# A change to a kernel

A Trainium2 kernel in Tile. Each change is traced through the code before it is run; then its result is given, and at the end why.

## The inputs

From the reference program:

~~~python
D_MODEL = 1024
BATCH = 1
SEQ = 512
DEPTH = 2
CHUNK = 64
EPS = 1e-6
ROPE_BASE = 10000.0
RET_HEADS = 4
RET_DIM = 128
RET_VDIM = 128
ATT_HEADS = 8
ATT_DIM = 64
ATT_LEFT_CHUNKS = 8
REL_CLIP = 128
REL_SIZE = CHUNK - 1 + REL_CLIP + 1
SB_HEADS = 16
SB_DIM = 64
SB_BLOCK = 128
N_EXPERTS = 16
N_GROUPS = 4
TOP_K = 2
D_EXPERT = 512
N_EVEN = (DEPTH + 1) // 2
N_ODD = DEPTH // 2
RET_W = RET_HEADS * RET_DIM
RET_VW = RET_HEADS * RET_VDIM
ATT_W = ATT_HEADS * ATT_DIM
EVEN_IN = 2 * RET_W + 2 * RET_VW + 3 * ATT_W
EVEN_MIX = RET_VW + ATT_W
EVEN_SPLITS = (RET_W, 2 * RET_W, 2 * RET_W + RET_VW, 2 * RET_W + 2 * RET_VW,
               2 * RET_W + 2 * RET_VW + ATT_W, 2 * RET_W + 2 * RET_VW + 2 * ATT_W)
SB_W = SB_HEADS * SB_DIM
ODD_IN = 3 * SB_W
kernel_name = "hybrid_retention_chunkattn_stickbreaking_grouped_moe"
_drawn_inputs = setup_inputs
def setup_inputs(seed: int = 0) -> dict:
    key = jax.random.key(seed)
    ks = jax.random.split(key, 20)
    def nrm(k, shape, s):
        return jax.random.normal(k, shape, jnp.float32) * s
    return {
        "x": nrm(ks[0], (BATCH, SEQ, D_MODEL), 1.0),
        "c": nrm(ks[1], (BATCH, D_MODEL), 1.0),
        "ada_w": nrm(ks[2], (DEPTH, D_MODEL, 6 * D_MODEL), 0.5 * D_MODEL ** -0.5),
        "ada_b": nrm(ks[3], (DEPTH, 6 * D_MODEL), 0.02),
        "norm1_g": 1.0 + nrm(ks[4], (DEPTH, D_MODEL), 0.02),
        "norm2_g": 1.0 + nrm(ks[5], (DEPTH, D_MODEL), 0.02),
        "even_w_in": nrm(ks[6], (N_EVEN, D_MODEL, EVEN_IN), D_MODEL ** -0.5),
        "even_w_out": nrm(ks[7], (N_EVEN, EVEN_MIX, D_MODEL), EVEN_MIX ** -0.5),
        "att_q_norm_g": 1.0 + nrm(ks[8], (N_EVEN, ATT_DIM), 0.02),
        "att_k_norm_g": 1.0 + nrm(ks[9], (N_EVEN, ATT_DIM), 0.02),
        "att_rel_bias": nrm(ks[10], (N_EVEN, ATT_HEADS, REL_SIZE), 0.2),
        "odd_w_in": nrm(ks[11], (N_ODD, D_MODEL, ODD_IN), D_MODEL ** -0.5),
        "odd_w_out": nrm(ks[12], (N_ODD, SB_W, D_MODEL), SB_W ** -0.5),
        "router_w": nrm(ks[13], (D_MODEL, N_EXPERTS), D_MODEL ** -0.5),
        "router_b": nrm(ks[14], (N_EXPERTS,), 0.01),
        "exp_w_gate": nrm(ks[15], (DEPTH, N_EXPERTS, D_MODEL, D_EXPERT), D_MODEL ** -0.5),
        "exp_w_up": nrm(ks[16], (DEPTH, N_EXPERTS, D_MODEL, D_EXPERT), D_MODEL ** -0.5),
        "exp_w_down": nrm(ks[17], (DEPTH, N_EXPERTS, D_EXPERT, D_MODEL), D_EXPERT ** -0.5),
    }
def setup_inputs(seed=0):
    import zlib
    import numpy as np
    out = dict(_drawn_inputs(seed))
    spreads = {}
    factors = {'norm1_g': 2.99, 'att_q_norm_g': 8.0, 'att_k_norm_g': 6.861, 'att_rel_bias': 4.237}
    for name, (base, spread) in spreads.items():
        noise = np.random.default_rng([zlib.crc32(name.encode()), seed]).standard_normal(out[name].shape)
        drawn = base * np.exp(spread * noise) if base else spread * noise
        out[name] = __import__('jax').numpy.asarray(drawn.astype(out[name].dtype))
    for name, factor in factors.items():
        out[name] = (out[name] * factor).astype(out[name].dtype)
    return out
~~~

## The kernel

This version passes the check below. Parts that the changes do not touch are left out, as marked.

~~~python
import numpy as np
import concourse.bass as bass
import concourse.bacc as bacc
import concourse.tile as tile
from concourse import mybir
from concourse.bass_utils import run_bass_kernel_spmd
from concourse.masks import make_identity
F32 = mybir.dt.float32
F32R = mybir.dt.float32r
BF = mybir.dt.bfloat16
I32 = mybir.dt.int32
AF = mybir.ActivationFunctionType
ALU = mybir.AluOpType
AX = mybir.AxisListType
# ... lines 15 to 18 left out
NK = 8
NE = 16
# ... lines 21 to 23 left out
NX = 7
NS = 3
NU = 3
LP = NE - NS - 1
NL = 2 + NX
PP = True
NQ = (slice(0, 2), slice(2, 3), slice(3, 4))
OB = 2
# ... lines 32 to 38 stand in the diff
HU = (3,)
XG = 2
BA = ((), ())
MA = 1
MB = 1
XA = ((0,), ())
RG = {1: (0, 1), 3: (2, 3)}
# ... lines 46 to 48 left out
UM = 10
HB = 3
FO = (False, False)
ADV = ((0, 1), (0, 2), (1, 0), (1, 1), (1, 2))
FA = (0, 0, 4, 4)
FE = (0.5, 0.5)
FP = 0
QE = ("A", "A", "A")
HD = 2
# ... lines 58 to 64 stand in the diff
        self.tc, self.nc, self.a, self.taps = tc, tc.nc, a, taps or {}
        self.n = 0
        self.jobs = iter(())
    def nm(self, s):
        self.n += 1
        return f"{s}_{self.n}"
    def tap(self, name, dst, src):
        if name in self.taps:
            self.nc.sync.dma_start(dst(self.taps[name]), src)
    def rsqrt(self, pool, ssum, n, N, tag, more=None):
# ... lines 75 to 77 left out
        if more is None:
            nc.vector.tensor_scalar(m, ssum, N * EPS, None, ALU.add)
        else:
            nc.vector.scalar_tensor_tensor(m, ssum, N * EPS, more, ALU.add, ALU.add)
        nc.vector.tensor_scalar(y, m.bitcast(I32), -0.5, float(0x5F3759DF + ((N.bit_length() - 1) << 22)), ALU.mult, ALU.add)
        nc.vector.tensor_scalar(hh, m, -0.5 / N, None, ALU.mult)
        yf = y.bitcast(F32)
        for _ in range(3):
# ... lines 86 to 94 left out
    def split(self, raw, pool=None, tags=("wh", "wl")):
# ... lines 96 to 98 left out
        nc.vector.tensor_tensor(l, raw, h.bitcast(F32), ALU.subtract)
        return h, l
    def wload(self, src, pool=None, tag="w", t=None):
        if t is None:
            t = (pool or self.ring).tile([128, 1024], F32, tag=tag, name=self.nm("w"))
        sh = src.shape
        dst = t
        if len(sh) == 3:
            dst = t.rearrange("p (k n) -> p k n", k=sh[1])
        self.nc.sync.dma_start(dst, src)
        return t
    def ada_bias(self, v):
        t = self.adap.tile([128, 512], F32, tag="adab", name=self.nm("adab"))
        (self.nc.sync if QA else self.nc.gpsimd).dma_start(t, v[:, None, :].to_broadcast([4, 32, 512]))
        return t
    def ada_first(self, l, qt):
        nc, a = self.nc, self.a
        if qt == 0:
            self.A1[l], self.B1[l] = (self.cst.tile([128, 8], F32, name=f"{n}{l}") for n in ("sc", "sh"))
# ... lines 118 to 132 left out
        sh, sc = self.B1[l][:, ks], self.A1[l][:, ks]
        nc.vector.tensor_tensor(sc, v[:, 1], bT[:, 1], ALU.add)
        nc.vector.scalar_tensor_tensor(sc, sc, 1.0, self.n1g[:, l, ks], ALU.add, ALU.mult)
        nc.vector.tensor_tensor(sh, v[:, 0], bT[:, 0], ALU.add)
    def ada_jobs(self, l, q, dve=False):
# ... lines 138 to 177 left out
        sh = self.cst.tile([128, 2, 4], F32, name=f"sh{l}{q}")
# ... lines 179 to 234 left out
    def proj(self, hT, w, col, mode, pre=(), fill=True, korder=(0, 1, 2, 3)):
        nc = self.nc
        ps = [self.mm.tile([128, 512], F32, tag="mm", name=self.nm("mm")) for _ in range(4)]
        for n, kp in enumerate(korder):
            raw = pre[kp] if kp < len(pre) else self.pslab(w, col, kp)
            wh, wl = self.split(raw)
            for kk in range(2):
                k = kp * 2 + kk
                first, last = n + kk == 0, n == 3 and kk == 1
# ... lines 244 to 254 left out
    def even(self, xsrc):
# ... lines 256 to 264 left out
        self.jobs = self.all_jobs()
# ... lines 266 to 298 left out
        for p in range(4):
            pTs, hs = [], []
            for hh in range(2):
# ... lines 302 to 304 left out
                hs.append((bt, self.sp.tile([128, 1280], F32, tag="s", name=self.nm("s")),
# ... lines 306 to 419 left out
    def outproj(self, l, mix, w, xsrc, dst, korder):
# ... lines 421 to 442 left out
        self.early = [self.u1.tile([128, 1024], F32, tag="u1", name=self.nm("we")) for _ in range(EU)]
# ... lines 444 to 447 left out
        def add(t, ps, half):
# ... lines 449 to 458 left out
            xt = self.xap.tile([128, 4, 128], F32, tag="xt", name=self.nm("xt"), bufs=2)
# ... lines 460 to 470 left out
        W = []
# ... lines 472 to 516 left out
        self.yt, self.g2, self.xg = xs[2], xs[3], xs[0:XG]
# ... lines 518 to 532 left out
    def odd(self, xsrc):
# ... lines 534 to 537 left out
        self.jobs = self.all_jobs()
        mix = []
        off = [0, 129, 386, 771]
        W = 1284
# ... lines 542 to 613 left out
    def gate(self, ts, lp, r, lb):
        nc, sm, n, t0 = self.nc, self.gt, len(ts), ts[0]
        T = lambda shape, tag, dt=F32, **k: sm.tile(shape, dt, tag=tag, name=self.nm(tag), **k)
        if t0 == 0:
            X = lambda shape, tag, dt=F32: self.xt.tile(shape, dt, tag=tag, name=self.nm(tag))
# ... lines 619 to 621 left out
        G = self.g
# ... lines 623 to 630 left out
        sh = [128, n * 4, 4, 4]
# ... lines 632 to 634 left out
        nc.vector.tensor_tensor(gt, vj, vi, ALU.is_gt)
        nc.vector.tensor_tensor(eq, eq, self.low[:, None, :, :].to_broadcast(sh), ALU.mult)
        nc.vector.tensor_tensor(gt, gt, eq, ALU.add)
        rank, is2 = T([128, n * 4, 4], "rank"), T([128, n * 4, 4], "is2")
        nc.vector.tensor_reduce(rank, gt, AX.X, ALU.add)
        nc.vector.scalar_tensor_tensor(is2, rank, 1.5, sel, ALU.is_lt, ALU.mult)
        gs, gm, gm2, fb = T([128, n, 4], "gs"), T([128, n], "gm"), T([128, n], "gm2"), T([128, n, 4], "fb")
        nc.vector.tensor_reduce(gs.rearrange("p t g -> p (t g)"), is2, AX.X, ALU.add)
        nc.vector.tensor_reduce(gm, gs, AX.X, ALU.max)
        if n == 1:
            nc.vector.scalar_tensor_tensor(gs[:, 0], gs[:, 0], gm, self.first, ALU.is_equal, ALU.mult)
            nc.vector.tensor_reduce(gm2, gs, AX.X, ALU.max)
            nc.vector.tensor_scalar(fb[:, 0], gs[:, 0], gm2, None, ALU.is_equal)
        else:
            nc.vector.tensor_tensor(gs, gs, gm[:, :, None].to_broadcast([128, n, 4]), ALU.is_equal)
            nc.vector.tensor_tensor(gs, gs, self.first[:, None, :].to_broadcast([128, n, 4]), ALU.mult)
            nc.vector.tensor_reduce(gm2, gs, AX.X, ALU.max)
            nc.vector.tensor_tensor(fb, gs, gm2[:, :, None].to_broadcast([128, n, 4]), ALU.is_equal)
        rk3 = rank.rearrange("p (t g) j -> p t g j", t=n)
        for i in range(n):
            fbb = fb[:, i, :, None].to_broadcast([128, 4, 4])
            for k in range(2):
                nc.vector.scalar_tensor_tensor(C[:, i, k].rearrange("p (g j) -> p g j", g=4), rk3[:, i], float(k), fbb,
                                               ALU.is_equal, ALU.mult)
# ... lines 659 to 665 left out
        tmp, hi = T(s4, "tmp"), T([128, n, 2], "hi")
        nc.vector.tensor_tensor(tmp, C, self.io128[:, None, None, 0:16].to_broadcast(s4), ALU.mult)
        nc.vector.tensor_reduce(hi, tmp, AX.X, ALU.add)
        tmp2, w, rs = T(s4, "tmp2"), G["w"][:, tr], T([128, n], "rs")
        nc.vector.tensor_tensor(tmp2, C, sc[:, :, None, :].to_broadcast(s4), ALU.mult)
        nc.vector.tensor_reduce(w, tmp2, AX.X, ALU.add)
        nc.vector.tensor_tensor(rs, w[:, :, 0], w[:, :, 1], ALU.add)
        nc.vector.reciprocal(rs, rs)
        nc.vector.tensor_tensor(w, w, rs[:, :, None].to_broadcast([128, n, 2]), ALU.mult)
        mk, R = T([128, n, 2, NE], "mk"), T([128, n, 2, 2, NE], "R")
        nc.vector.tensor_tensor(mk, self.io128[:, None, None, 0:NE].to_broadcast([128, n, 2, NE]),
                                hi[:, :, :, None].to_broadcast([128, n, 2, NE]), ALU.is_equal)
        nc.vector.tensor_tensor(R[:, :, :, 0], mk, self.tok1[:, tr, None, None].to_broadcast([128, n, 2, NE]), ALU.mult)
        nc.vector.tensor_tensor(R[:, :, :, 1], mk, w[:, :, :, None].to_broadcast([128, n, 2, NE]), ALU.mult)
        tmp3, lo = T(s4, "tmp3"), T([128, n, 2], "lo")
        nc.vector.tensor_tensor(tmp3, C, pp[:, :, None, :].to_broadcast(s4), ALU.mult)
        nc.vector.tensor_reduce(lo, tmp3, AX.X, ALU.add)
        pi = self.aux.tile([128, 2, NE], F32, tag="aux", name=self.nm("inv"))
        for t in ts:
            for k in range(2):
                oh = T([128, 128], "oh", bufs=OB)
                nc.vector.tensor_scalar(oh, self.io128, lo[:, t - t0, k:k + 1], None, ALU.is_equal)
# ... lines 688 to 694 left out
    def gate_idx(self):
        return self.indices(self.g["sl"], NE, "", self.gt)
    def indices(self, sl, n, sfx, pool, gidx=None):
# ... lines 698 to 700 left out
        f1 = pool.tile([128, n], F32, tag="f1", name=self.nm("f1"))
        if gidx is None:
            gidx = self.rt.tile([128, n], I32, tag="gidx" + sfx, name=self.nm("gidx"))
        nc.vector.tensor_scalar(z, tk, 0.5, None, ALU.is_lt)
        nc.vector.scalar_tensor_tensor(f1, z, 4096.0, tk, ALU.mult, ALU.add)
        self.last_dve = nc.vector.tensor_scalar(gidx, f1, -1.0, None, ALU.add)
        return gidx, sl
    def counts(self, l):
        nc, sm, G = self.nc, self.xt, self.g
        T = lambda shape, tag, dt=F32: sm.tile(shape, dt, tag=tag, name=self.nm(tag))
        R = lambda shape, tag, dt: self.rt.tile(shape, dt, tag=tag, name=self.nm(tag))
        pc = self.logp.tile([128, 16], F32, tag="log", name=self.nm("cnt"))
        for t in range(NT):
            nc.tensor.matmul(pc, self.ones, G["Cb"][:, t, :], start=(t == 0), stop=(t == 3))
# ... lines 715 to 746 stand in the diff
        nc.vector.tensor_tensor(Pm, pe[:, None, NS:].to_broadcast(sh), self.io128[:, 0:M, None].to_broadcast(sh), ALU.is_equal)
        nc.vector.tensor_tensor(big[0:1, 0], Pm[0:1], self.io128[0:1, None, NS:NE].to_broadcast([1, M, M]), ALU.mult)
        nc.vector.tensor_reduce(pf, big[0:1, 0], AX.X, ALU.add)
        nc.vector.tensor_copy(self.perm, pf)
        (nc.gpsimd if PP else nc.vector).tensor_tensor(big, Pm[:, None, :, :].to_broadcast(s4),
# ... lines 752 to 758 stand in the diff
        ex, cum, xo, own = (T([128, 16], i) for i in ("ex", "cum", "xo", "own"))
        nc.vector.tensor_scalar(ex, n_e, 128.5, None, ALU.is_gt)
        nc.vector.scalar_tensor_tensor(ex, n_e, 256.5, ex, ALU.is_gt, ALU.add)
        nc.vector.scalar_tensor_tensor(ex, n_e, 384.5, ex, ALU.is_gt, ALU.add)
        nc.vector.tensor_scalar(own, pe, LP - 2.0, 32.0, ALU.is_equal, ALU.mult)
        nc.vector.tensor_tensor(own, own, n_e, ALU.add)
        nc.vector.tensor_scalar(own, own, 192.5, None, ALU.is_lt)
        nc.vector.scalar_tensor_tensor(own, pe, LP - NU + 0.5, own, ALU.is_gt, ALU.mult)
        nc.vector.scalar_tensor_tensor(own, pe, float(LP), own, ALU.is_equal, ALU.max)
        nc.vector.tensor_tensor(ex, ex, own, ALU.subtract)
        nc.vector.tensor_scalar(ex, ex, 0.0, None, ALU.max)
# ... lines 770 to 783 stand in the diff
        nc.vector.scalar_tensor_tensor(qq, pos, 383.5, qq, ALU.is_gt, ALU.add)
        nc.vector.tensor_tensor(qa, qq, xo[:, None, :].to_broadcast([128, 4, 16]), ALU.add)
        z, d, li, up = T([128, 4, 16], "z2"), T([128, 4, 16], "d2"), T([128, 16], "li"), T([128, 16], "up")
        nc.vector.tensor_scalar(li, pe, -1.0 - LP, -2.0, ALU.add, ALU.max)
        nc.vector.tensor_scalar(up, pe, LP - 2.0, 64.0, ALU.is_equal, ALU.mult)
        s3 = [128, 4, 16]
        nc.vector.scalar_tensor_tensor(z, qq, 1.0, own[:, None, :].to_broadcast(s3), ALU.is_equal, ALU.mult)
        nc.vector.tensor_tensor(d, li[:, None, :].to_broadcast(s3), qa, ALU.subtract)
        nc.vector.tensor_tensor(d, d, z, ALU.mult)
        nc.vector.tensor_tensor(qa, qa, d, ALU.add)
        nc.vector.tensor_tensor(z, z, up[:, None, :].to_broadcast(s3), ALU.mult)
        nc.vector.scalar_tensor_tensor(qa, qq, 0.5, qa, ALU.is_gt, ALU.mult)
        lo = T([128, 4, 16], "xlo")
        nc.vector.scalar_tensor_tensor(lo, qq, -128.0, pos, ALU.mult, ALU.add)
        nc.vector.tensor_tensor(lo, lo, z, ALU.add)
        tmp, v = T([128, 4, 2, 16], "xtmp"), T([128, 2, 4, 2], "xv")
        for i, src in ((0, qa), (1, lo)):
            nc.vector.tensor_tensor(tmp, G["C"], src[:, :, None, :].to_broadcast([128, 4, 2, 16]), ALU.mult)
            nc.vector.tensor_reduce(v[:, i], tmp, AX.X, ALU.add)
        px = self.logp.tile([128, 2 * NL], F32, tag="log", name=self.nm("xinv"))
        R = T([128, 4, 2, 2, NL], "xR")
        for t in range(NT):
            yield
            for k in range(2):
                for i, val in ((0, self.tok1[:, t:t + 1]), (1, G["w"][:, t, k:k + 1])):
                    nc.vector.tensor_scalar(R[:, t, k, i], self.lists, v[:, 0, t, k:k + 1], val,
                                            ALU.is_equal, ALU.mult)
                oh = sm.tile([128, 128], F32, tag="oh", name=self.nm("oh"), bufs=2)
                nc.vector.tensor_scalar(oh, self.io128, v[:, 1, t, k:k + 1], None, ALU.is_equal)
                nc.tensor.matmul(px, oh, R[:, t, k].rearrange("p a n -> p (a n)"), start=(t + k == 0),
                                 stop=(t == 3 and k == 1))
# ... lines 815 to 820 stand in the diff
        order = []
        for r, tg, n in rings:
            order += [(r, tg)] * n
        wi, si = [0], [0]
        def spool():
            si[0] += 1
            return self.wsp2 if si[0] % (HB + HD) >= HB else self.wsp
        def slab(src, t=None):
            if t is not None:
                return self.wload(src, t=t)
            r, tg = order[wi[0] % len(order)]
            wi[0] += 1
            t = early[tg].pop(0) if early.get(tg) else r.tile([128, 1024], F32, tag=tg, name=self.nm("w"))
            return self.wload(src, t=t)
        def load(e, dyn=False, tiles=(None,) * 8, part=2, sel=range(8)):
            es = bass.ds(e, 1) if dyn else slice(e, e + 1)
            gu = [a[w][l, es].rearrange("a k p n -> p (a k) n") for w in ("w_gate", "w_up")]
            dn = a["w_down"][l, es].rearrange("a f n -> (a f) n")
            GU, Dn = [], []
            if part != 1:
                GU = [slab(gu[i % 2][:, i // 2, :], t) for i, t in zip(sel, tiles)]
            if part != 0:
                Dn = [slab(dn[f * 128:(f + 1) * 128, :], tiles[f]) for f in range(4)]
            return GU[0::2], GU[1::2], Dn
        def col(c):
            tabs, i = (base, c) if c < NS else (self.placed, c - NS) if c < NE else ((self.ovt[2], self.ovt[1]), c - NE)
            return tabs[0][:, i:i + 1], tabs[1][:, 1, i:i + 1]
        def gather(c, X, n=128):
            nc.gpsimd.indirect_dma_start(out=X[0:n], out_offset=None, in_=self.hbuf[0:S, :],
                                         in_offset=bass.IndirectOffsetOnAxis(ap=col(c)[0][0:n], axis=0),
                                         bounds_check=S - 1, oob_is_err=False)
            return X
        early = dict(u1=self.early, u=[self.u.tile([128, 1024], F32, tag="u", name=self.nm("we")) for _ in range(UM - 3)])
        fix = [self.u.tile([128, 2, 4, 128], F32R, tag="u", name=self.nm("fix")) for _ in range(3)]
        fewT = m.tile([128, 16, 64], F32, tag="fewT", name=self.nm("fewT"), bufs=1)
        def turn(src, n, tag, tiles, raw):
            full = {}
            for g in range(n // 4):
# ... lines 859 to 870 left out
                nc.vector.tensor_tensor(H[:, 1, a:b], pt[:, a:b], H[:, 0, a:b].bitcast(F32), ALU.subtract)
            return tiles, full
        def xT(X, mode=BA):
            return turn(X, 8, "xT", fix[0:2], [2 * kp + i for kp in mode[0] for i in range(2)])
        def act(c, pg, pu, he=None):
            if he is None:
                he = m.tile([128, 512], F32, tag="he", name=self.nm("he"), bufs=1)
            nc.scalar.activation(he, pg, AF.Silu)
            nc.vector.scalar_tensor_tensor(he, pu, col(c)[1], he, ALU.mult, ALU.mult)
            return he
        def scatter(y, idx):
            nc.gpsimd.indirect_dma_start(out=dst[:, :], out_offset=bass.IndirectOffsetOnAxis(ap=idx, axis=0),
                                         in_=y, in_offset=None, bounds_check=S - 1, oob_is_err=False, compute_op=ALU.add)
        def finish(c, pd, y=None):
            y = self.yt if y is None else y
            for h in range(2):
                s = slice(h * 512, (h + 1) * 512)
                nc.vector.tensor_tensor(y[:, s], pd[h], self.g2[:, s], ALU.mult)
            scatter(y, col(c)[0])
        def bank(tag="mm"):
            return self.mm.tile([128, 512], F32, tag="mm", name=self.nm("mo"))
        def stageA(c, XT, G, U, mid=None, more=None, he=None):
            XT, full = XT
            pg, pu = bank(), bank()
            t = None
            for kp in range(4):
                if kp == MA and mid:
                    t = mid()
                if 2 * kp not in full:
                    gh, gl = self.split(G[kp], spool())
                    uh, ul = self.split(U[kp], spool())
                if more and kp == 0:
                    more.turn()
                for kk in range(2):
                    k = kp * 2 + kk
                    s = slice(kk * 512, (kk + 1) * 512)
                    st, sp = (k == 0), (k == NK - 1)
                    if k in full:
                        nc.tensor.matmul(pg, full[k], G[kp][:, s], start=st, stop=sp)
                        nc.tensor.matmul(pu, full[k], U[kp][:, s], start=st, stop=sp)
                        continue
                    xh, xl = XT[k // 4][:, 0, k % 4, :], XT[k // 4][:, 1, k % 4, :]
                    nc.tensor.matmul(pg, xh, gh[:, s], start=st, stop=False)
                    nc.tensor.matmul(pg, xh, gl[:, s], start=False, stop=False)
                    nc.tensor.matmul(pu, xh, uh[:, s], start=st, stop=False)
                    nc.tensor.matmul(pu, xh, ul[:, s], start=False, stop=False)
                    nc.tensor.matmul(pg, xl, gh[:, s], start=False, stop=sp)
                    nc.tensor.matmul(pu, xl, uh[:, s], start=False, stop=sp)
                    if more:
                        more.a(k, (gh[:, s], gl[:, s]), (uh[:, s], ul[:, s]))
            he = act(c, pg, pu, he)
            if more:
                more.act()
            return he, t
        def heT(he, mode=BA, f=2):
            return turn(he, 4, "heT", fix[f:f + 1], mode[1])
        def stageB(c, ht, Dn, mid=None, at=MB, more=None, yo=None):
            (t,), full = ht
            pd = [bank(), bank()]
            r, parts = None, []
            for f in range(4):
                if f == at and mid:
                    r = mid()
                st, sp = f == 0, f == 3
                if f in full:
                    tri = ((full[f], Dn[f]),)
                else:
                    dh, dl = self.split(Dn[f], spool())
                    tri = ((t[:, 0, f], dh), (t[:, 0, f], dl), (t[:, 1, f], dh))
                for i, (x, y) in enumerate(tri):
                    for h in range(2):
                        nc.tensor.matmul(pd[h], x, y[:, h * 512:(h + 1) * 512], start=(st and i == 0),
                                         stop=(sp and i == len(tri) - 1))
                if more:
                    parts.append((f, dh, dl))
            finish(c, pd, yo)
            if more:
                more.b(parts)
                more.end()
            return r
        def slot(dt=F32, shape=(128, 1024)):
            r, tg = order[wi[0] % len(order)]
# ... lines 953 to 964 stand in the diff
                for k in range(m):
                    nc.tensor.transpose(pt[:, k, :], src[:, k * 128:(k + 1) * 128], self.ident[u.o, u.o])
                nc.scalar.copy(dst, pt)
            def turn(u):
                u.turned(u.X, 8, u.xt)
            def turn2(u):
                u.turned(u.he, 4, u.ht)
            def beside(u, ps, x, ys, st, sp):
                w, k = 8 * u.n, 64 // u.n
                for i, r in enumerate(u.at):
                    nc.tensor.matmul(ps[r, 0:w], x, ys[i // k][:, (i % k) * w:(i % k + 1) * w], start=st, stop=sp,
                                     tile_position=(0, r.start))
            def a(u, G, U, mid=None):
                ps, t = bank(), None
                for kp in range(4):
                    if kp == MA and mid:
                        t = mid()
                    for kk in range(2):
                        k, s = kp * 2 + kk, slice(kk * 512, (kk + 1) * 512)
                        u.beside(ps, u.xt[:, k], (U[kp][:, s], G[kp][:, s]), k == 0, k == NK - 1)
                w, h = 8 * u.n, len(u.at) // 2
                for i in range(h):
                    s = slice(i * w, (i + 1) * w)
                    nc.scalar.activation(u.he[:, s], ps[u.at[h + i], 0:w], AF.Silu)
                    nc.vector.scalar_tensor_tensor(u.he[:, s], ps[u.at[i], 0:w], u.w[u.o], u.he[:, s], ALU.mult, ALU.mult)
                return t
            def b(u, Dn, mid=None):
                pd, t = bank(), None
                for f in range(4):
                    if f == MB and mid:
                        t = mid()
                    u.beside(pd, u.ht[:, f], (Dn[f][:, 0:512], Dn[f][:, 512:1024]), f == 0, f == 3)
# ... lines 997 to 1004 stand in the diff
                u.c, u.X, u.he = c, X, X[:, 0:512]
                u.xt = xt
            def turn(u):
                turn(u.X, 8, "xT", u.xt, [])
            def banks(u):
                u.p = [self.logp.tile([128, 512], F32, tag="log", name=self.nm("uo")),
                       self.aux.tile([128, 512], F32, tag="aux", name=self.nm("uo"))]
            def a(u, k, g, up):
                if k == 0:
                    u.banks()
                for i, (x, j) in enumerate(((0, 0), (0, 1), (1, 0))):
                    for p, y in zip(u.p, (g[j], up[j])):
                        nc.tensor.matmul(p, u.xt[k // 4][:, x, k % 4, :], y, start=(k == 0 and i == 0),
                                         stop=(k == NK - 1 and i == 2))
            def act(u):
                act(u.c, *u.p, u.he)
            def turn2(u):
                u.ht = u.xt[0]
                turn(u.he, 4, "heT", [u.ht], [])
            def b(u, parts):
                u.banks()
                for q in range(2):
                    for f, dh, dl in parts:
                        for i, (x, y) in enumerate(((0, dh), (0, dl), (1, dh))):
                            nc.tensor.matmul(u.p[q], u.ht[:, x, f, :], y[:, q * 512:(q + 1) * 512],
                                             start=(f == 0 and i == 0), stop=(f == 3 and i == 2))
            def end(u):
                finish(u.c, u.p, u.X)
        def get(p, c, n=128):
            return gather(c, self.xg[p % XG], n)
        X0, X1 = get(0, 0), get(1, 1)
        W, held = {}, []
        for e in range(3):
            W[e] = load(e, part=0, sel=range(min(8, HO - wi[0])))[:2]
            held += [x for y in zip(*W[e]) for x in y] + W[e][0][len(W[e][1]):]
            if e == 1:
                D0 = load(0, part=1)[2]
# ... lines 1042 to 1055 stand in the diff
            ti, lv, more = [0], v % 10 // 2, v % 2
            seq = [0, 1, 2] + [NS + r for r in PL[lv]]
            at = {c: p for p, c in enumerate(seq)}
# ... lines 1059 to 1070 stand in the diff
            def which(p):
                return (seq[p], False) if p < NS else (place(seq[p]), True)
            def loadW(p):
                Ws[p] = load(*which(p), nxt(8), 0)[:2]
            jobs = {}
# ... lines 1076 to 1082 stand in the diff
                    return None
                if p in few:
                    job(p).turn()
                    return None
                return xT(Xs[p])
            def turnH(p):
                if p in few:
                    job(p).turn2()
                    return None
                r = heT(he, BA, 2 if p < NE - 1 else 1)
# ... lines 1093 to 1095 left out
            def A(p, XT, mid):
                un = units.get(p)
                if p in few:
                    return job(p).a(*Ws[p], mid)
                full = un if isinstance(un, Full) else None
                _, t = stageA(seq[p], XT, *Ws[p], mid, full, he)
# ... lines 1102 to 1105 left out
            def B(p, ht, mid):
                if p in few:
# ... lines 1108 to 1110 left out
                y = self.xg[(p - 1) % XG] if p == NE - 1 else None
                r = stageB(seq[p], ht, Ds[p], mid, MB, full, y)
                if un and not full:
                    un.b(Ds[p])
                return r
            A(0, turnX(0), None)
            self.places()
            XT = turnX(1)
# ... lines 1119 to 1125 stand in the diff
                if e + 1 < NE:
                    h = A(e + 1, XT, lambda: turnH(e))
                    Ds[e + 1] = load(*which(e + 1), nxt(4), 1)[2]
                if e + 3 < NE:
                    loadW(e + 3)
                if e == 0:
                    nc.sync.dma_start(self.g2, g2.partition_broadcast(128))
                if e < NE - 2:
                    Xs[e + 2] = get(e + 2, seq[e + 2], few.get(e + 2, 128))
                if e == 5 and more:
                    for i in (1, 0):
                        nc.gpsimd.memset(xtra[i], 0.0)
                        gather(NE + i, xtra[i])
                    units[at[NE - 1]] = Full(NE, xtra[0], sp)
                    units[at[NE - 2]] = Few(64, NE + 1, xtra[1], 0)
                    units[at[NE - 3]] = Few(32, NE + 1, xtra[1], 64, idx=self.ovt[3])
                if e < NE - 2:
                    XT = B(e, h, lambda: turnX(e + 2))
                elif e == NE - 2:
# ... lines 1145 to 1184 stand in the diff
    N = Net(tc, a, taps)
    with ExitStack() as es:
        P = lambda name, bufs, **k: es.enter_context(tc.tile_pool(name=name, bufs=bufs, **k))
        N.cst = cst = P("cst", 1)
        N.sm = P("sm", 2)
        N.rt = P("rt", 1)
        N.ring = P("ring", RW)
        N.u = P("um", UM)
        N.u1 = P("u1", 8)
        dram = P("dram", 1, space=bass.MemoryType.DRAM)
        N.mod = mod = dram.tile([2, 6144], F32, name="mod")
        xbuf = dram.tile([S, D], F32, name="xbuf")
        N.hbuf = dram.tile([S, D], F32, name="hbuf")
        out = a["out"]
        N.ident = cst.tile([128, 128], F32, name="ident")
        make_identity(nc, N.ident)
        c = cst.tile([128, 8], F32, name="c")
        nc.sync.dma_start(c, a["c"])
        N.cs = cs = cst.tile([128, 8], F32, name="cs")
        N.ones32 = cst.tile([128, 32], F32, name="ones32")
        nc.gpsimd.memset(N.ones32, 1.0)
        nc.scalar.activation(cs, c, AF.Silu)
        N.crep = cst.tile([128, 8, 32], F32, name="crep")
        nc.vector.tensor_copy(N.crep, cs[:, :, None].to_broadcast([128, 8, 32]))
        N.n1g = cst.tile([128, 2, 8], F32, name="n1g")
        nc.gpsimd.dma_start(N.n1g, a["n1g"])
        N.n2g = cst.tile([128, 2, 8], F32, name="n2g")
        nc.gpsimd.dma_start(N.n2g, a["n2gT"])
        N.bT = cst.tile([128, 16], F32, name="bT")
        nc.gpsimd.dma_start(N.bT, a["ada_bT"])
        N.qkg = cst.tile([128, 2], F32, name="qkg")
        nc.gpsimd.dma_start(N.qkg, a["qkg"])
        nc.vector.tensor_scalar(N.qkg[:, 0:1], N.qkg[:, 0:1], 0.125, None, ALU.mult)
        N.rw = cst.tile([128, 8, 16], F32, name="rw")
        nc.gpsimd.dma_start(N.rw, a["router_w"].rearrange("(k p) e -> p k e", p=128))
        N.rb = cst.tile([128, 16], F32, name="rb")
        nc.gpsimd.dma_start(N.rb, a["router_b"].partition_broadcast(128))
        N.io128 = cst.tile([128, 128], F32, name="io128")
        nc.gpsimd.iota(N.io128, [[1, 128]], base=0, channel_multiplier=0, allow_small_or_imprecise_dtypes=True)
        N.tok1 = cst.tile([128, 4], F32, name="tok1")
        nc.gpsimd.iota(N.tok1, [[128, 4]], base=1, channel_multiplier=1, allow_small_or_imprecise_dtypes=True)
        N.zero16 = cst.tile([128, 16], F32, name="zero16")
        nc.gpsimd.memset(N.zero16, 0.0)
        N.ties = cst.tile([128, NE - NS], F32, name="ties")
        nc.gpsimd.iota(N.ties, [[1, NE - NS]], base=0, channel_multiplier=0, allow_small_or_imprecise_dtypes=True)
        nc.vector.tensor_scalar(N.ties, N.ties, 1.0 / 32, None, ALU.mult)
        N.lists = cst.tile([128, NL], F32, name="lists")
# ... lines 1232 to 1239 stand in the diff
        N.low = cst.tile([128, 4, 4], F32, name="low")
        nc.gpsimd.memset(N.low, 0.0)
        for i in range(1, 4):
            nc.gpsimd.memset(N.low[:, i, 0:i], 1.0)
        N.ones = cst.tile([128, 128], BF, name="ones")
        nc.gpsimd.memset(N.ones, 1.0)
        N.tri = cst.tile([128, 128], BF, name="tri")
        nc.gpsimd.affine_select(N.tri, N.ones, [[1, 128]], ALU.is_gt, 0.0, base=0, channel_multiplier=-1)
        N.identb = cst.tile([128, 128], BF, name="identb")
        make_identity(nc, N.identb)
        N.maskb = cst.tile([128, 128], BF, name="maskb")
        nc.gpsimd.memset(N.maskb, 0.0)
        nc.gpsimd.affine_select(N.maskb, N.maskb, [[-1, 128]], ALU.is_gt, NEG, base=0, channel_multiplier=1)
        N.A1, N.B1, N.B2 = [None] * 2, [None] * 2, [None] * 2
        def front(l):
            xs, dst = (a["x"], xbuf) if l == 0 else (xbuf, out)
            ep, er = ExitStack(), ExitStack()
            def P2(st, name, bufs, **k):
                return st.enter_context(tc.tile_pool(name=f"{name}{l}", bufs=bufs, reuse_waits="tile", **k))
# ... lines 1259 to 1266 left out
            def jobs():
                for ll, q in ((0, 1), (0, 2), (1, 0)) if l == 0 else ((1, 1), (1, 2)):
                    yield from N.ada_jobs(ll, q, (ll, q) in ADV)
            N.all_jobs = jobs
            N.sp = P2(er, "sp", 2, side="right")
# ... lines 1272 to 1290 left out
            N.xt = P2(eb, "xt", 1, side="right")
# ... lines 1292 to 1307 left out
def prep(inp):
# ... lines 1309 to 1311 left out
    r["c"] = f(f(inp["c"])[0].reshape(8, 128).T)
# ... lines 1313 to 1316 left out
    r["ada_bT"] = f(r["ada_b"][0, 0:2048].reshape(16, 128).T)
# ... lines 1318 to 1338 left out
    same, later = (m // 64) == (n // 64), (n // 64) > (m // 64)
# ... lines 1340 to 1352 left out
~~~

## The check

Each version is built for the chip and then run in the instruction-level simulator with its race detector on. The run must end, and the outputs must be finite and agree with the reference within bounds. A version can fail by a data race, a semaphore race, a deadlock, NaN or inf, wrong values, a read of memory that it has not written, or a refusal by the build. The simulator fills memory that was never written with NaN and refuses most reads of bytes that still belong to an earlier tile. Tile gives a tile its slot at its first write; tiles of one tag take their slots in the order in which the code first writes them, while other ready work may be reordered; a deadlock over slots is found when the kernel is built.

## Change 1, to the kernel above

~~~diff
--- before.py
+++ after.py
@@ -32,7 +32,7 @@
 RW = 13
 R5 = 3
 R6 = 2
-HO = 25
+HO = 27
 QA = 1
 QB = 4
 EU = 4
@@ -58,7 +58,7 @@
 SM = (32, 64)
 LV = ((0, 0), (0, 5), (6, 9))
 AO = ((15, 5, 4, 2), (12, 2, 4, 5))
-PL = (tuple(range(13)), (5, 6, 0, 7, 8, 1, 9, 10, 2, 11, 12, 3, 4), (0, 9, 1, 6, 10, 2, 11, 3, 12, 7, 4, 8, 5))
+PL = (tuple(range(13)), (5, 6, 0, 7, 8, 1, 9, 10, 2, 11, 12, 3, 4), (0, 9, 1, 6, 10, 2, 11, 3, 12, 7, 8, 4, 5))
 FN = (1, 3)
 class Net:
     def __init__(self, tc, a, taps=None):
@@ -715,32 +715,37 @@
         n_e = self.n_e = T([128, 16], "n_e")
         nc.vector.tensor_copy(n_e, pc)
         M = NE - NS
-        few, ns, c3, kf, f1 = T([1, 3, M], "few"), T([1, 3], "ns"), T([1, 3], "c3"), T([1, 3], "kf"), T([1, 1], "fst")
-        nc.vector.tensor_tensor(few, n_e[0:1, None, NS:].to_broadcast([1, 3, M]),
-                                self.lims[:, 0:3, None].to_broadcast([1, 3, M]), ALU.is_lt)
+        few, ns, c6, kf, f1 = T([1, 6, M], "few"), T([1, 6], "ns"), T([1, 6], "c6"), T([1, 4], "kf"), T([1, 3], "fst")
+        nc.vector.tensor_tensor(few, n_e[0:1, None, NS:].to_broadcast([1, 6, M]),
+                                self.lims[:, 0:6, None].to_broadcast([1, 6, M]), ALU.is_lt)
         nc.vector.tensor_reduce(ns, few, AX.X, ALU.add)
-        nc.vector.tensor_tensor(c3, ns, self.lims[:, 3:6], ALU.is_gt)
+        nc.vector.tensor_tensor(c6, ns, self.lims[:, 6:12], ALU.is_gt)
         nc.vector.tensor_scalar(kf[:, 0:1], ns[:, 1:2], LV[1][1] - 0.5, 2.0, ALU.is_gt, ALU.mult)
-        nc.vector.scalar_tensor_tensor(kf[:, 1:2], c3[:, 0:1], 2.0, c3[:, 1:2], ALU.mult, ALU.mult)
-        nc.vector.scalar_tensor_tensor(kf[:, 2:3], kf[:, 0:1], 1.0, c3[:, 2:3], ALU.add, ALU.subtract)
+        nc.vector.scalar_tensor_tensor(kf[:, 1:2], c6[:, 0:1], 2.0, c6[:, 1:2], ALU.mult, ALU.mult)
+        nc.vector.scalar_tensor_tensor(kf[:, 2:3], ns[:, 2:3], M - 0.5, kf[:, 0:1], ALU.is_lt, ALU.add)
         nc.vector.tensor_tensor(kf[:, 2:3], kf[:, 2:3], kf[:, 1:2], ALU.add)
-        nc.vector.tensor_reduce(f1, n_e[0:1, 0:FN[l]], AX.X, ALU.max)
-        nc.vector.tensor_scalar(f1, f1, SM[1] + 0.5, 10.0, ALU.is_lt, ALU.mult)
-        nc.vector.scalar_tensor_tensor(f1, kf[:, 2:3], float(AO[l][0] % 10), f1, ALU.is_equal, ALU.mult)
+        nc.vector.tensor_reduce(f1[:, 0:1], n_e[0:1, 0:FN[l]], AX.X, ALU.max)
+        nc.vector.tensor_scalar(f1[:, 0:1], f1[:, 0:1], SM[1] + 0.5, 10.0, ALU.is_lt, ALU.mult)
+        nc.vector.scalar_tensor_tensor(f1[:, 0:1], kf[:, 2:3], float(AO[l][0] % 10), f1[:, 0:1], ALU.is_equal, ALU.mult)
+        nc.vector.scalar_tensor_tensor(kf[:, 3:4], f1[:, 0:1], 1.0, kf[:, 2:3], ALU.add, ALU.add)
+        nc.vector.tensor_reduce(f1[:, 1:2], n_e[0:1, 0:NS], AX.X, ALU.max)
+        nc.vector.tensor_reduce(f1[:, 2:3], c6[:, 2:6], AX.X, ALU.min)
+        nc.vector.scalar_tensor_tensor(f1[:, 1:2], f1[:, 1:2], 128.5, f1[:, 2:3], ALU.is_lt, ALU.mult)
         self.kase = R([1, 1], "kase", I32)
-        self.last_kase = nc.vector.tensor_tensor(self.kase, f1, kf[:, 2:3], ALU.add)
+        nc.vector.tensor_tensor(self.kase, kf[:, 3:4], f1[:, 1:2], ALU.mult)
+        self.pe = T([128, 16], "pe")
+        nc.gpsimd.memset(self.pe[:, 0:NS], 0.0)
         self.perm = R([1, M], "perm", I32)
         self.placed = (R([128, M], "gidxp", I32), R([128, 2, M], "slp", F32))
         self.ovt = (R([1, NX + 1], "cnt", I32), R([128, 2, NL], "slx", F32), R([128, NL], "gidxx", I32), R([64, 1], "low64", I32))
     def places(self):
         nc, sm, n_e = self.nc, self.xt, self.n_e
         T = lambda shape, tag, dt=F32: sm.tile(shape, dt, tag=tag, name=self.nm(tag))
-        pe = self.pe = T([128, 16], "pe")
+        pe = self.pe
         M = NE - NS
         sh, s4 = [128, M, M], [128, 2, M, M]
         key, Pm, big, pf = T([128, M], "key"), T(sh, "Pm"), T(s4, "big"), T([1, M], "pf")
         gidx, slp = self.placed
-        nc.gpsimd.memset(pe[:, 0:NS], 0.0)
         nc.vector.tensor_tensor(key, n_e[:, NS:], self.ties, ALU.add)
         nc.vector.tensor_tensor(Pm, key[:, None, :].to_broadcast(sh), key[:, :, None].to_broadcast(sh), ALU.is_lt)
         nc.vector.tensor_reduce(pe[:, NS:], Pm, AX.X, ALU.add)
@@ -752,7 +757,7 @@
                                                        self.g["sl"][:, :, None, NS:].to_broadcast(s4), ALU.mult)
         nc.vector.tensor_reduce(slp, big, AX.X, ALU.add)
         self.indices(slp, M, "p", sm, gidx)
-    def overflow(self):
+    def overflow(self, lists):
         nc, sm, G = self.nc, self.xt, self.g
         T = lambda shape, tag, dt=F32: sm.tile(shape, dt, tag=tag, name=self.nm(tag))
         n_e, pe = self.n_e, self.pe
@@ -770,14 +775,9 @@
         nc.vector.tensor_tensor_scan(cum, ex, self.zero16, 0.0, ALU.add, ALU.add)
         nc.vector.tensor_tensor(xo, cum, ex, ALU.subtract)
         nc.vector.tensor_tensor(xo, xo, own, ALU.subtract)
-        xid, xe = T([1, NX, 16], "xid"), T([1, NX + 1], "xe")
-        nc.vector.tensor_tensor(xid, cum[0:1, None, :].to_broadcast([1, NX, 16]),
-                                self.io128[0:1, 0:NX, None].to_broadcast([1, NX, 16]), ALU.is_le)
-        nc.vector.tensor_reduce(xe[:, 0:NX], xid, AX.X, ALU.add)
-        nc.vector.tensor_scalar(xe[:, 0:NX], xe[:, 0:NX], 15.0, None, ALU.min)
-        nc.vector.tensor_copy(xe[:, NX:NX + 1], cum[0:1, 15:16])
         cnt, slx, gidx, low64 = self.ovt
-        nc.vector.tensor_copy(cnt, xe)
+        if lists:
+            self.lists_of(cum, cnt)
         pos, qq, qa = G["pos"], T([128, 4, 16], "qq"), T([128, 4, 16], "qa")
         nc.vector.tensor_scalar(qq, pos, 127.5, None, ALU.is_gt)
         nc.vector.scalar_tensor_tensor(qq, pos, 255.5, qq, ALU.is_gt, ALU.add)
@@ -815,6 +815,15 @@
         nc.vector.tensor_copy(slx, px.rearrange("p (a n) -> p a n", a=2))
         self.indices(slx, NL, "x", sm, gidx)
         nc.vector.tensor_copy(low64, gidx[64:128, 1:2])
+    def lists_of(self, cum, cnt):
+        nc = self.nc
+        xid, xe = (self.xt.tile(sh, F32, tag=tag, name=self.nm(tag)) for sh, tag in (([1, NX, 16], "xid"), ([1, NX + 1], "xe")))
+        nc.vector.tensor_tensor(xid, cum[0:1, None, :].to_broadcast([1, NX, 16]),
+                                self.io128[0:1, 0:NX, None].to_broadcast([1, NX, 16]), ALU.is_le)
+        nc.vector.tensor_reduce(xe[:, 0:NX], xid, AX.X, ALU.add)
+        nc.vector.tensor_scalar(xe[:, 0:NX], xe[:, 0:NX], 15.0, None, ALU.min)
+        nc.vector.tensor_copy(xe[:, NX:NX + 1], cum[0:1, 15:16])
+        nc.vector.tensor_copy(cnt, xe)
     def moe(self, l, base, dst, g2):
         nc, tc, a, m = self.nc, self.tc, self.a, self.mo
         rings = [(self.ring, "w", RW), (self.ring5, "w5", R5), (self.u1, "u1", EU), (self.u, "u", UM - 3), (self.u1, "u1", 8 - EU - 2 - XG), (self.ring6, "w6", R6)]
@@ -953,12 +962,13 @@
             wi[0] += 1
             return r.tile(list(shape), dt, tag=tg, name=self.nm("t"))
         class Few:
-            def __init__(u, n, c, X, o, he=None, y=None, idx=None, last=0):
+            def __init__(u, n, c, X, o, he=None, y=None, idx=None, last=0, yo=None):
                 u.X, u.o, u.n = X[o:o + n], slice(o, o + n), n
                 u.at = [slice((o + i) % 128, (o + i) % 128 + n) for i in range(0, 128, n)]
                 u.xt, u.ht = fewT[:, 0:8, 0:n], fewT[:, 8 + 4 * last:12 + 4 * last, 0:n]
                 u.he = (X if he is None else he)[u.o, 0:512]
-                u.y, (i, u.w) = X if y is None else y, col(c)
+                yo = o if yo is None else yo
+                u.y, (i, u.w) = (X if y is None else y)[yo:yo + n], col(c)
                 u.idx = i[0:n] if idx is None else idx[0:n]
             def turned(u, src, m, dst):
                 pt = self.aux.tile([128, m, u.n], F32, tag="aux", name=self.nm("tr"))
@@ -997,8 +1007,8 @@
                 w = 8 * u.n
                 for i, r in enumerate(u.at):
                     s = slice(i * w, (i + 1) * w)
-                    nc.vector.tensor_tensor(u.y[u.o, s], pd[r, 0:w], self.g2[r, s], ALU.mult)
-                scatter(u.y[u.o], u.idx)
+                    nc.vector.tensor_tensor(u.y[:, s], pd[r, 0:w], self.g2[r, s], ALU.mult)
+                scatter(u.y, u.idx)
                 return t
         class Full:
             def __init__(u, c, X, xt):
@@ -1042,14 +1052,12 @@
                 held += D0
         self.counts(l)
         he = m.tile([128, 512], F32, tag="he", name=self.nm("he"), bufs=1)
-        xtra = early["u"]
-        wi[0] += len(xtra)
-        w0 = wi[0]
-        for t in (he, fewT[:, 0], *xtra):
+        xtra, w0 = held[-2:], wi[0]
+        for t in (he, fewT[:, 0]):
             nc.gpsimd.memset(t[0:1, 0:1], 0.0)
         for t in fix:
             nc.scalar.copy(t[0:1, 0, 0, 0:1], self.ident[0:1, 0:1])
-        kase = nc.values_load(self.kase[0:1, 0:1], min_val=0, max_val=15)
+        kase = nc.values_load(self.kase[0:1, 0:1], min_val=0, max_val=16)
         def place(c):
             return nc.sync.value_load(self.perm[0:1, c - NS:c - NS + 1], min_val=0, max_val=NE - 1)
         def rest(v):
@@ -1059,12 +1067,12 @@
             few = {at[NS + r]: SM[r >= LV[lv][0]] for r in range(LV[lv][1])}
             few.update({p: SM[1] for p in range(FN[l] if v > 9 else 0)})
             wi[0] = w0
-            own = [slot(F32R if more else F32) for _ in range(len(order) - len(held) - len(xtra))]
-            ring = held if more else xtra + own + held
+            own = [slot(F32R if more else F32) for _ in range(len(order) - len(held))]
+            ring = held[:-2] if more else own + held
+            if more:
+                sp = [t.rearrange("p (a k n) -> p a k n", a=2, k=4) for t in own]
             Ws, Ds, Xs = {0: W[0], 1: W[1]}, {0: D0}, {0: X0, 1: X1}
             units = {}
-            if more:
-                sp = [t.rearrange("p (a k n) -> p a k n", a=2, k=4) for t in own]
             def nxt(n):
                 ti[0] += n
                 return [ring[(ti[0] - n + i) % len(ring)] for i in range(n)]
@@ -1076,7 +1084,7 @@
             def job(p):
                 if p not in jobs:
                     y = self.yt if p < NE - 1 else self.xg[(p - 1) % XG]
-                    jobs[p] = Few(few[p], seq[p], self.xg[p % XG], 0, he, y, last=int(p == NE - 1))
+                    jobs[p] = Few(few[p], seq[p], self.xg[p % XG], 0, he, y, last=int(p == NE - 1), yo=64 * (p % 2))
                 return jobs[p]
             def turnX(p):
                 if p >= NE:
@@ -1119,7 +1127,7 @@
             n2 = 8 - len(W[2][0]) - len(W[2][1])
             G, U, _ = load(2, False, nxt(n2), 0, range(8 - n2, 8))
             Ws[2] = (W[2][0] + U, W[2][1] + G) if n2 % 2 else (W[2][0] + G, W[2][1] + U)
-            steps = self.overflow()
+            steps = self.overflow(v == 1) if more else iter(())
             for e in range(NE):
                 if e:
                     next(steps, None)
@@ -1145,40 +1153,37 @@
                     h = B(e, h, lambda: turnH(e + 1))
                 else:
                     B(e, h, None)
+        def lists():
+            cnt = self.ovt[0]
+            nx = nc.values_load(cnt[0:1, NX:NX + 1], min_val=0, max_val=NX)
+            xid = [nc.sync.value_load(cnt[0:1, j:j + 1], min_val=0, max_val=NE - 1) for j in range(NX)]
+            sets = (held[0:8], held[8:16])
+            def ahead(j):
+                gather(NE + 2 + j, self.xg[j % XG])
+                load(xid[j], True, sets[j % 2], 0)
+            def extras(j):
+                W = sets[j % 2]
+                with tc.If(nx > j):
+                    Dn = load(xid[j], True, held[16:20], 1)[2]
+                    stageA(NE + 2 + j, xT(self.xg[j % XG], XA), W[0::2], W[1::2], he=he)
+                    if j + 1 < NX:
+                        with tc.If(nx > j + 1):
+                            ahead(j + 1)
+                    stageB(NE + 2 + j, heT(he, XA), Dn)
+                    if j + 1 < NX:
+                        extras(j + 1)
+            with tc.If(nx > 0):
+                ahead(0)
+            extras(0)
         def pick(vs):
             if not vs:
-                return rest(1)
-            with tc.If(kase == vs[0]) as some:
+                rest(1)
+                return lists()
+            with tc.If(kase == vs[0] + 1) as some:
                 rest(vs[0])
             with some.Else():
                 pick(vs[1:])
         pick(AO[l])
-        cnt = self.ovt[0]
-        nx = nc.values_load(cnt[0:1, NX:NX + 1], min_val=0, max_val=NX)
-        xid = [nc.sync.value_load(cnt[0:1, j:j + 1], min_val=0, max_val=NE - 1) for j in range(NX)]
-        pools = []
-        while len(pools) < 20:
-            pools.append(order[wi[0] % len(order)])
-            wi[0] += 1
-        xw = [r.tile([128, 1024], F32, tag=tg, name=self.nm("xw")) for r, tg in pools]
-        sets = (xw[0:8], xw[8:16])
-        def ahead(j):
-            gather(NE + 2 + j, self.xg[j % XG])
-            load(xid[j], True, sets[j % 2], 0)
-        def extras(j):
-            W = sets[j % 2]
-            with tc.If(nx > j):
-                Dn = load(xid[j], True, xw[16:20], 1)[2]
-                he, _ = stageA(NE + 2 + j, xT(self.xg[j % XG], XA), W[0::2], W[1::2])
-                if j + 1 < NX:
-                    with tc.If(nx > j + 1):
-                        ahead(j + 1)
-                stageB(NE + 2 + j, heT(he, XA), Dn)
-                if j + 1 < NX:
-                    extras(j + 1)
-        with tc.If(nx > 0):
-            ahead(0)
-        extras(0)
 def body(tc, a, taps=None):
     from contextlib import ExitStack
     nc = tc.nc
@@ -1232,8 +1237,9 @@
         nc.gpsimd.iota(N.lists, [[1, NL]], base=-1, channel_multiplier=0, allow_small_or_imprecise_dtypes=True)
         for i in range(2):
             nc.gpsimd.memset(N.lists[:, i:i + 1], -1.0 - i)
-        N.lims = cst.tile([1, 6], F32, name="lims")
-        for i, v in enumerate((SM[0] + 0.5, SM[1] + 0.5, 128.5, LV[2][0] - 0.5, LV[2][1] - 0.5, NE - NS - 0.5)):
+        N.lims = cst.tile([1, 12], F32, name="lims")
+        lims = [*SM, 128, 160, 192, 256]
+        for i, v in enumerate([v + 0.5 for v in lims] + [v - 0.5 for v in (*LV[2], *range(NE - NS - NU, NE - NS + 1))]):
             nc.gpsimd.memset(N.lims[:, i:i + 1], v)
         N.first = cst.tile([128, 4], F32, name="first")
         nc.gpsimd.iota(N.first, [[-1, 4]], base=4, channel_multiplier=0, allow_small_or_imprecise_dtypes=True)
~~~

### Trace

1. Hunks in the diff's order.
- `HO` 25 to 27: number of slabs loaded ahead of the branches (tags w, w5, u1, u).
- `PL[2]`: ranks 4 and 8 swap places.
- `counts`: `few`, `ns`, `c6` grow to six entries, `kf` to 4, `f1` to 3; `kase` becomes (case + 1) times a fit flag; the `pe` tile and its memset move here; `last_kase` goes.
- `places`: uses `self.pe`.
- `overflow(lists)`: the `cnt` arithmetic moves to `lists_of`.
- `Few`: new `yo`, and `u.y` is sliced at construction.
- `moe`: `xtra = held[-2:]`, no memset on it, `max_val=16`.
- `rest`: new `own` and `ring`, `job` passes `yo`, `overflow` only when `more`.
- Tail: `lists()` runs in the default branch only, using `held`; `xw` goes.
- `lims` becomes [1, 12].

2. Load-ahead count. `order` holds 13 w + 3 w5 + 4 u1 + 7 u + 0 u1 + 2 w6 = 29. e=0 takes 0..7; e=1 takes 8..15, then `D0` 16..19; e=2 takes `min(8, 27 - 20)` = 7, entries 20..26. Entries 20..26 are exactly the seven tiles of `early["u"]`, so each pop finds a tile. With `fix` the u tag has 10 tiles for `UM = 10`. First writes come as seven loads, then the `scalar.copy` on `fix`, which matches the creation order. Nothing needs an eleventh slot.

3. Completing expert 2. `W[2]` has GU indices 0..6: four gates, three ups. `held` gets 6 by the zip plus the fourth gate, 7 in all, so `len(held)` = 27. Then n2 = 1 and `load(2, False, nxt(1), 0, range(7, 8))` loads index 7, which is `w_up` block 3, returned under the name G with U empty. n2 is odd, so `Ws[2] = (W[2][0] + U, W[2][1] + G)` gives 4 gates and 4 ups. The odd case puts the up block where it belongs.

4. Do ring tiles get overwritten before use when `more` is set? `ring = held[:-2]`, 25 tiles. ring[0] takes the rest of W2, after A(0) read held[0]. e=0 after A(1): Ds[1] = 1..4, W3 = 5..12, whose old contents are W0 and W1, both consumed. e=1 after A(2): Ds[2] = 13..16 (16 is D0, and B(0) is issued); W4 = 17..24, old D0 and W2. e=2: Ds[3] = 0..3, W5 = 4..11, old Ds[1] and W3. At any load the live set is Ds[e], Ds[e+1], W[e+2], W[e+3] = 24 tiles, at most 25. The same rotation holds to e=12, the last `loadW`.

5. The ring without `more`: `own` = 29 - 27 = 2 w6 slots, ring 29. nxt(1) = own[0]; Ds[1] = own[1], held[0..2]; W3 = held[3..10]; Ds[2] = held[11..14]; W4 = held[15..22], where D0 is finished by B(0) and W2 by A(2); Ds[3] = held[23..26]. Each overwritten tile has had its last read earlier in the code, and Tile orders the WAR.

6. Can `xtra` destroy live weights? held[25], held[26] are expert 2's up block 2 and gate block 3, last read in A(2), issued at e=1. They are outside the `more` ring. `nc.gpsimd.memset(xtra[i], 0.0)` is at e == 5 and covers the full tile before the gather. The dropped one-element memset is covered because the weight loads already wrote both tiles before the branches. The branches without `more` use them as ordinary ring tiles.

7. `lims`: six values 32.5, 64.5, 128.5, 160.5, 192.5, 256.5, then 5.5, 8.5, 9.5, 10.5, 11.5, 12.5. Twelve, all memset. `c6[2:6]` all one means at least 10 of 13 within 128, 11 within 160, 12 within 192, 13 within 256. The minimum is multiplied by (max of experts 0..2 < 128.5). Broadcast shapes are [1, 6, 13] on partition 0. The operations are ordinary fp32 compares and reductions, with partial writes of `f1` and `kf` each before its read.

8. Is that flag sufficient for skipping the lists? In `overflow`, LP = 12. `own` is one at pe 10 if n + 32 < 192.5, at pe 11 if n < 192.5, and always at pe 12. With the flag, those three have at most 32, 64 and 128 spare rows, and `own` cancels their `ex`. The units are `Few(32)` at NE-3, `Few(64)` at NE-2 and `Full` at NE-1. Nothing remains for lists. For a case without `more`, ns[2] = 13 and experts 0..2 are within 128, so no overflow rows exist and `iter(())` is right. An even case with a large fixed expert now gets kase 0.

9. Case numbers: `kf[2]` = (ns2 < 12.5) + kf0 + kf1, the old value rewritten, 0..5. Adding 0 or 10, plus 1, gives at most 16, equal to `max_val=16`. `pick` compares with `vs[0] + 1`; 0 matches nothing and falls to `rest(1)` then `lists()`. v = 1 has `more` = 1 and `overflow(True)`, which writes `cnt` in `lists_of` before `lists()` reads it. Elsewhere `cnt` is unread; `slx`, `gidx`, `low64` are read only for c >= NE, under `more`.

10. `pe`: columns 0..2 are zeroed once in `counts`; `places` writes 3..15 in each branch before `overflow` reads them. No branch allocates another tile of that tag, so the contents stay.

11. `Few` with `yo`: p even gives rows 0.., p odd rows 64..; n is 32 or 64, so the end is at most 128. `tensor_tensor(u.y[:, s], pd[r, 0:w], self.g2[r, s])`: the only SBUF input is `g2`, PSUM is the other, so the two-SBUF-input quadrant hazard of the Trainium skill's VectorE page does not arise. Output starts are 0 or 64. n=32: four strips of 256 columns; n=64: two of 512; all 1024 columns are written before `scatter(u.y, u.idx)`. The index starts at partition 0 while data starts at 64; `Few(32, ..., 64, idx=self.ovt[3])` has the same pairing in its arguments. Units leave `yo` None, hence o, the old rows.

12. For p = 15, y is xg[0][64:], and X is xg[1]. xg[0] was expert 14's input, turned at B(12), so its readers precede. A wholly Few pair 14, 15 has `ht` at 8:12 and 12:16, so `turnH(15)` inside B(14) does not touch B(14)'s operand.

13. `PL[2]` is still a permutation of 0..12. Ranks 10, 11, 12 sit at p = 7, 9, 11, unchanged and all beyond e == 5 + 1. p = 13 becomes rank 8 (n = 64), p = 14 rank 4 (n = 32). `at` derives from `seq` and `few` from `at`, so gather length and index agree.

14. `lists()`: sets held[0:8], held[8:16], down tiles held[16:20]: disjoint, F32 [128, 1024] as `xw` was. `stageA(..., he=he)` writes the outer `he`, and `heT(he, XA)` reads it; no local binding shadows it. Gate and up alternate as `W[0::2]`, `W[1::2]`. j+1 loads into the other set while j's down weights remain. `g2` was loaded in `rest(1)`. xg[0] is still being scattered when `ahead(0)` gathers; Tile tracks that tile, so the gather waits.

15. Is `last_kase` read somewhere? No printed line reads it; some lines are left out. Space: `few` grows by 156 bytes and `lims` by 24, small; the total cannot be formed. No new PSUM tile.

16. Weighing: no fault stands. The riskiest new access is the reuse of `held[-2:]` as `xtra`; it is closed by `ring = held[:-2]` and the full memset at e == 5, after A(2). The residual doubt lies in a left-out user of `last_kase` and in the small space growth. The forecast is that the version passes.

Verdict before the run: it passes the check (chance of passing: 86 in 100).

### Result

The version passed the check. It also gave the right result on a Trainium2 chip.

## Why change 1 passed

A near version deadlocked:

~~~text
DeadlockException: Deadlock detected!
Tile t_760_4089 (needed by I-4858, InstTensorCopy from kernel.py::879) is waiting for a slot of tag 'w' of pool 'ring' (bufs=13); all of that tag's slots are held by w_588_3029, w_589_3031, w_590_3033, w_591_3035, w_592_3037, w_593_3039, w_594_3041, w_595_3043, w_596_3045, w_597_3047, w_598_3049, w_599_3051, w_600_3053.
Tile wh_860_4935 (needed by I-4937, InstTensorCopy from kernel.py::98) is waiting for a slot of tag 'wh' of pool 'wsp0' (bufs=3); all of that tag's slots are held by wh_845_4845, wh_847_4849, wh_858_4931.
[cut]
~~~

From that version to this one:

~~~diff
--- before.py
+++ after.py
@@ -1068,19 +1068,13 @@
             few.update({p: SM[1] for p in range(FN[l] if v > 9 else 0)})
             wi[0] = w0
-            own = [slot() for _ in range(len(order) - len(held))]
-            ring = own + held
+            own = [slot(F32R if more else F32) for _ in range(len(order) - len(held))]
+            ring = held[:-2] if more else own + held
+            if more:
+                sp = [t.rearrange("p (a k n) -> p a k n", a=2, k=4) for t in own]
             Ws, Ds, Xs = {0: W[0], 1: W[1]}, {0: D0}, {0: X0, 1: X1}
             units = {}
             def nxt(n):
-                r = []
-                while len(r) < n:
-                    if ti[0] == len(ring):
-                        ti[0] = 0
-                        if more and len(ring) == len(order):
-                            for t in own + xtra:
-                                ring.remove(t)
-                    r.append(ring[ti[0]])
-                    ti[0] += 1
-                return r
+                ti[0] += n
+                return [ring[(ti[0] - n + i) % len(ring)] for i in range(n)]
             def which(p):
                 return (seq[p], False) if p < NS else (place(seq[p]), True)
@@ -1148,5 +1142,4 @@
                     Xs[e + 2] = get(e + 2, seq[e + 2], few.get(e + 2, 128))
                 if e == 5 and more:
-                    sp = [slot(F32R).rearrange("p (a k n) -> p a k n", a=2, k=4) for _ in own]
                     for i in (1, 0):
                         nc.gpsimd.memset(xtra[i], 0.0)
~~~

The place that could most easily break is where the `Full` unit's two `sp` tiles get their slots. `order` has 29 entries, and the first 27 (13 of them tag `w`) are `held`. `own` therefore takes entries 27 and 28, the two `w6` slots. With `more`, the version types them `F32R`, views them as `sp` and keeps them out of the ring with `ring = held[:-2] if more else own + held`. No further slot is asked for.

The near version kept `own` as plain weight tiles and called `slot(F32R)` again at `e == 5`. `wi[0]` is then 29, and 29 % 29 = 0 gives tag `w`. The message names exactly that: a `t` tile waits for tag `w`, `bufs=13`, with `w_588_3029` to `w_600_3053` holding every slot. These are likely `held[0:13]`. They are loaded before the branches and used inside them, so in this kernel they cannot be released before `t_760_4089` is written. The `InstTensorCopy` is likely the first write of `sp` in the unit's `turn`; the `wh_860_4935` wait is likely a consequence.

The deciding rule is that tiles of one tag share `bufs` slots, and a slot is taken at first write. The check's text states the first-write half, and the message shows the sharing: one tag, `bufs=13`, thirteen holders. The near version gave no program; this one also passed on the chip.

The trace in hindsight. The forecast was right. Step 5 has the deciding fact, "`own` = 29 - 27 = 2 w6 slots", and step 4 the 25-tile ring. No step says that with `more` these two tiles become `sp`, nor asks where a further slot would come from. Step 16 ranks `xtra` first, so the slot risk is only half closed.

Step 4 is false in one place: "Ds[3] = 0..3, W5 = 4..11, old Ds[1] and W3". `ring[0]` held the last up block of expert 2, loaded by `nxt(1)` and last read in `A(2)` at e=1. The overwrite is still safe.

Step 15 rests on left-out lines for `last_kase` and on an unformed space total; the passing build settles both.

To carry over. When a change moves scratch tiles into or out of a rotating list of slots, count the allocation index at each `slot` call. Check that the tag it lands on has a slot not held by tiles that later code still loads or reads, nor by tiles loaded before the branches and used inside them.
